# A change to a kernel

A Trainium2 kernel in raw Bass. Each change is traced through the code before it is run; then its result is given, and at the end why.

## The inputs

From the reference program:

~~~python
D_MODEL = 1024
BATCH = 1
SEQ = 2048
DEPTH = 1
DEC_BATCH = 8
DEC_SEQ = 16
PAST_LEN = 512
CHUNK = 64
QBLOCK = 128
N_HEADS = 8
QK_NOPE = 64
QK_ROPE = 32
V_DIM = 64
Q_LORA = 256
KV_LORA = 256
ROPE_THETA = 10000.0
MLA_WIDTH = N_HEADS * V_DIM
ATTN_SCALE = 1.0 / math.sqrt(QK_NOPE + QK_ROPE)
POOL_WINDOWS = (2, 4, 8, 16)
N_POOL_GROUPS = 4
POOL_WIDTH = D_MODEL - MLA_WIDTH
POOL_GROUP_W = POOL_WIDTH // N_POOL_GROUPS
POOL_HIST = max(POOL_WINDOWS) - 1
IN_WIDTH = Q_LORA + KV_LORA + QK_ROPE + POOL_WIDTH
D_FF = 2816
CONV_W = 3
PLE_DIM = 256
ALPHA = (2 * DEPTH) ** 0.25
BETA = (8 * DEPTH) ** -0.25
LN_EPS = 1e-5
RMS_EPS = 1e-6
NEG = -1e30
kernel_name = "mla_pool_convffn_deepnorm_stream_step"
_drawn_inputs = setup_inputs
def setup_inputs(seed: int = 0) -> dict:
    key = jax.random.key(seed)
    ks = jax.random.split(key, 32)
    f32 = jnp.float32
    nrm = lambda k, shape, std: jax.random.normal(k, shape, f32) * std
    return {
        "x_prompt": nrm(ks[0], (BATCH, SEQ, D_MODEL), 1.0),
        "x_sample": nrm(ks[1], (DEC_BATCH, DEC_SEQ, D_MODEL), 1.0),
        "cache_ckv": nrm(ks[2], (DEPTH, DEC_BATCH, PAST_LEN, KV_LORA), 1.0),
        "cache_krope": nrm(ks[3], (DEPTH, DEC_BATCH, PAST_LEN, QK_ROPE), 1.0),
        "state_pool": nrm(ks[4], (DEPTH, DEC_BATCH, POOL_HIST, POOL_WIDTH), 1.0),
        "state_ffn_conv": nrm(ks[5], (DEPTH, DEC_BATCH, CONV_W - 1, 2 * D_FF), 1.0),
        "p_prompt": nrm(ks[6], (DEPTH, BATCH, SEQ, PLE_DIM), 1.0),
        "p_sample": nrm(ks[7], (DEPTH, DEC_BATCH, DEC_SEQ, PLE_DIM), 1.0),
        "w_in": nrm(ks[8], (DEPTH, D_MODEL, IN_WIDTH), D_MODEL ** -0.5),
        "g_q": 1.0 + nrm(ks[9], (DEPTH, Q_LORA), 0.02),
        "w_q_b": nrm(ks[10], (DEPTH, Q_LORA, N_HEADS * (QK_NOPE + QK_ROPE)), Q_LORA ** -0.5),
        "g_kv": 1.0 + nrm(ks[11], (DEPTH, KV_LORA), 0.02),
        "w_kv_b": nrm(ks[12], (DEPTH, KV_LORA, N_HEADS * (QK_NOPE + V_DIM)), KV_LORA ** -0.5),
        "w_pool": nrm(ks[13], (DEPTH, N_POOL_GROUPS, POOL_GROUP_W, POOL_GROUP_W), POOL_GROUP_W ** -0.5),
        "s_pool": 1.0 + nrm(ks[14], (DEPTH, POOL_WIDTH), 0.02),
        "w_o": nrm(ks[15], (DEPTH, D_MODEL, D_MODEL), BETA * D_MODEL ** -0.5),
        "ln1_g": 1.0 + nrm(ks[16], (DEPTH, D_MODEL), 0.02),
        "ln1_b": nrm(ks[17], (DEPTH, D_MODEL), 0.02),
        "w_up": nrm(ks[18], (DEPTH, D_MODEL, 2 * D_FF), D_MODEL ** -0.5),
        "w_dw": nrm(ks[19], (DEPTH, CONV_W, 2 * D_FF), CONV_W ** -0.5),
        "b_dw": nrm(ks[20], (DEPTH, 2 * D_FF), 0.02),
        "w_down": nrm(ks[21], (DEPTH, D_FF, D_MODEL), BETA * D_FF ** -0.5),
        "w_pg": nrm(ks[22], (DEPTH, D_MODEL, D_MODEL), D_MODEL ** -0.5),
        "w_pe": nrm(ks[23], (DEPTH, PLE_DIM, D_MODEL), BETA * PLE_DIM ** -0.5),
        "ln2_g": 1.0 + nrm(ks[24], (DEPTH, D_MODEL), 0.02),
        "ln2_b": nrm(ks[25], (DEPTH, D_MODEL), 0.02),
    }
def setup_inputs(seed=0):
    import zlib
    import numpy as np
    out = dict(_drawn_inputs(seed))
    spreads = {}
    factors = {'cache_krope': 4.322,
     'g_q': 8.0,
     'g_kv': 2.817,
     's_pool': 8.0,
     'ln1_g': 2.822,
     'ln1_b': 2.811,
     'b_dw': 7.138,
     'ln2_g': 2.847,
     'ln2_b': 2.806}
    for name, (base, spread) in spreads.items():
        noise = np.random.default_rng([zlib.crc32(name.encode()), seed]).standard_normal(out[name].shape)
        drawn = base * np.exp(spread * noise) if base else spread * noise
        out[name] = __import__('jax').numpy.asarray(drawn.astype(out[name].dtype))
    for name, factor in factors.items():
        out[name] = (out[name] * factor).astype(out[name].dtype)
    return out
~~~

## The kernel

This version passes the check below. Parts that the changes do not touch are left out, as marked.

~~~python
from contextlib import ExitStack
import concourse.bass as bass
from concourse import mybir
F32 = mybir.dt.float32
F32R = mybir.dt.float32r
ACT = mybir.ActivationFunctionType
ALU = mybir.AluOpType
AX = mybir.AxisListType
P = 128
D = 1024
KD = D // P
SEQ = 2048
ROWS, NEW, PAST = 8, 16, 512
SAMPLE = ROWS * NEW
TOK = SEQ + SAMPLE
# ... lines 16 to 32 left out
class Arena:
    def __init__(self, nc, ctx, tag):
        self.nc, self.ctx, self.tag = nc, ctx, tag
    def sb(self, name, shape, dt=F32):
        return self.ctx.enter_context(self.nc.sbuf_tensor(f"{self.tag}_{name}", shape, dt))
    def bank(self, name):
        return self.ctx.enter_context(self.nc.psum_tensor(f"{self.tag}_{name}", [P, 512], F32))
    def sem(self, name):
        return self.nc.alloc_semaphore(name=f"{self.tag}_{name}")
def take(eng, met):
    eng.sem_inc(met, 1)
def f32(ap):
    return ap.bitcast(F32)
# ... lines 46 to 71 left out
def project(nc, g, hand, x_pair):
    with ExitStack() as ctx:
        ar = Arena(nc, ctx, "pj")
        sb, bank, sem = ar.sb, ar.bank, ar.sem
# ... lines 76 to 184 left out
        def _(sp):
# ... lines 186 to 195 left out
            def load_x(c, width=CW):
                for k in range(KD):
                    sp.wait_ge(split_lo, x_piece(c, k) - RAW + 1)
                    sp.dma_start(x_from(c, k), g["x_t"][k * P:(k + 1) * P, ds(c * CW, width)])\
                      .then_inc(landed[x_slot(k)], 16)
# ... lines 201 to 548 left out
def heads(nc, g, hand, x_pair):
    assert KEYS // 64 == PAST // 64
    with ExitStack() as ctx:
        ar, ars = Arena(nc, ctx, "hd"), Arena(nc, ctx, "sa")
        sb, sem = ar.sb, ar.sem
# ... lines 554 to 595 left out
        xhi, xlo, first_in = sem("xhi"), sem("xlo"), sem("first_in")
# ... lines 597 to 777 left out
        def _(act):
# ... lines 779 to 787 left out
            def copy(i):
                _, n = UNITS_H[i]
                act.wait_ge(done, i + 1)
                rows, by = (NOPE, SCALE) if n < 8 else (P, 1.0)
                if sample(i):
                    dst = q_s[0:NOPE, n, :]
                else:
                    dst = out[0:rows, ring(i), :]
                    if fills(i):
                        act.wait_ge(stored[ring(i)], 16 * fills(i))
                act.activation(dst, ps[i % H_BANKS][0:rows, 0:width(i)], ACT.Copy, scale=by).then_inc(copied, 1)
# ... lines 799 to 1133 left out
        self.odd = [odd[:, i, :] for i in range(4)]
# ... lines 1135 to 1157 left out
def phase_attend(nc, g):
    with ExitStack() as ctx:
        hand = Handover(nc, ctx)
# ... lines 1161 to 1168 left out
        odd = ar.sb("odd", [P, 4, SEQ], F32R)
# ... lines 1170 to 1176 left out
def attend(nc, g, pre):
    with ExitStack() as ctx:
        ar = Arena(nc, ctx, "at")
        sb, bank, sem = ar.sb, ar.bank, ar.sem
# ... lines 1181 to 1351 left out
        def _(act):
# ... lines 1353 to 1376 left out
            def opening(c):
# ... lines 1378 to 1498 left out
        def _(pe):
# ... lines 1500 to 1521 left out
            def turn(s):
# ... lines 1523 to 1559 left out
            def values(i):
# ... lines 1561 to 1564 left out
                if kt == 0:
                    pe.wait_ge(split_lo, piece(h, PIECES.index(("v", 0))))
# ... lines 1567 to 1598 left out
    pass
TT = TOK // P
# ... lines 1601 to 1607 stand in the diff
        ar = Arena(nc, ctx, "mx")
        sb, bank, sem = ar.sb, ar.bank, ar.sem
# ... lines 1610 to 1631 left out
        sig, prod, summed = sem("sig"), sem("prod"), sem("summed")
        powered = sem("powered")
        st_x, st_y = sem("st_x"), sem("st_y")
        W = pre.pieces + [(rest_hi[:, n, :], rest_lo[:, n, :]) for n in range(7)] + [pre.final]
# ... lines 1636 to 1642 stand in the diff
        idle_m = [m_raw[:, u].rearrange("p k t -> p (k t)") for u in range(2)]
        ahead_raw = {"A11": idle_m[0][:, H[0]], "A12": idle_m[0][:, H[1]], "S1": idle_m[1][:, H[0]],
# ... lines 1645 to 1652 stand in the diff
        slot = [pre.slot(n) for n in range(len(W))]
        def wait_piece(eng, n):
# ... lines 1655 to 1659 left out
        def _(sp):
            sp.sem_inc(st_x, 48)
            sp.sem_inc(st_y, 16)
# ... lines 1663 to 1675 left out
            def load_x(t, u):
                sp.dma_start(x_raw[:, u, :], g["x"][ds(t * P, P), :]).then_inc(x_in[u], 16)
# ... lines 1678 to 1689 left out
            def store_y(t):
                sp.wait_ge(summed, at(t, 1, 0))
                sp.dma_start(g["y0"][ds(t * P, P), :], gate).then_inc(st_y, 16)
# ... lines 1693 to 1746 left out
        def _(pool):
# ... lines 1748 to 1799 left out
            pool.wait_ge(ahead_in["A11"], 16)
            pool.wait_ge(ahead_in["S1"], 16)
            pool.wait_ge(resid, at(TT - 2, 2, 1))
            pool.tensor_tensor(a["S3"], a["A11"], a["S1"], ALU.subtract).then_inc(ahead_sum, 1)
            pool.wait_ge(ahead_sum, 1)
            pool.wait_ge(ahead_in["A22"], 16)
            pool.tensor_tensor(a["S1"], a["S1"], a["A22"], ALU.add).then_inc(ahead_sum, 1)
            pool.wait_ge(ahead_sum, 2)
            pool.tensor_tensor(a["S2"], a["S1"], a["A11"], ALU.subtract).then_inc(ahead_sum, 1)
            form(TT - 2)
            normalise(TT - 1, 0)
            pool.wait_ge(ahead_in["A12"], 16)
            pool.wait_ge(ahead_sum, 3)
            pool.tensor_tensor(a["S4"], a["A12"], a["S2"], ALU.subtract).then_inc(ahead_sum, 1)
            for name in AHEAD_POOL:
                pool.wait_ge(ahead_hi, AHEAD_HIGHS.index(name) + 1)
# ... lines 1816 to 1821 stand in the diff
                act.sem_inc(s, 2 * n)
            def weight(n):
# ... lines 1824 to 1834 left out
            def split_ahead(name):
                if name in AHEAD_SUMS:
                    act.wait_ge(ahead_sum, AHEAD_SUMS.index(name) + 1)
                else:
                    act.wait_ge(ahead_in[name], 16)
                act.wait_ge(mixed, at(TT - 1, 1, 0))
                act.activation(ahead[name][0], ahead_raw[name], ACT.Copy).then_inc(ahead_hi, 1)
# ... lines 1842 to 1878 left out
        def _(dve):
# ... lines 1880 to 1886 left out
            def residual(t, u, fill):
# ... lines 1888 to 1890 left out
                for i in range(2):
                    dve.scalar_tensor_tensor(work[:, u, H[i]], x_raw[:, u, H[i]], ALPHA, ps_m[i][:, :], ALU.mult,
                                             ALU.add).then_inc(resid, 1)
            def statistics(t, u):
# ... lines 1895 to 1901 left out
                dve.tensor_scalar(var_eps[:, u:u + 1], mv[:, u, 1:2], LN_EPS, None, ALU.add).then_inc(eps, 1)
# ... lines 1903 to 1906 left out
            def shift(t, u):
                dve.wait_ge(scaled, at(t, 1, 0))
                dve.tensor_tensor(work[:, u, :], work[:, u, :], ln_b, ALU.add).then_inc(shifted, 1)
# ... lines 1910 to 1916 left out
            def output(t, u):
                for i in range(2):
# ... lines 1919 to 1921 left out
                    dve.tensor_tensor(gate[:, H[i]], gate[:, H[i]], ps_e[i][:, :], ALU.mult).then_inc(prod, 1)
                dve.wait_ge(prod, at(t, 2, 1))
                dve.scalar_tensor_tensor(gate, work[:, u, :], ALPHA, gate, ALU.mult, ALU.add).then_inc(summed, 1)
# ... lines 1925 to 1940 left out
            with dve.Fori(0, 8) as it:
# ... lines 1942 to 1948 stand in the diff
            output(TT - 1, 0)
        @block.tensor
        def _(pe):
            for s, n in ((mixed, 1), (emb, 1), (turned, 2), (gated, 1)):
                pe.sem_inc(s, 2 * n)
# ... lines 1954 to 1967 left out
            def embed(t, u, first=False):
# ... lines 1969 to 1971 left out
                pe.wait_ge(prod, at(t - 1, 2, 1))
# ... lines 1973 to 1977 left out
            def turn(t, u):
# ... lines 1979 to 2018 left out
BLOCKS = (6, 6, 5)
FIRST = (0, 6, 12)
# ... lines 2021 to 2023 left out
PRODUCTS = 7
A11, A12, S2, S1, S3, S4, A22 = range(PRODUCTS)
B11, B21, T2, T1, T3, B22, T4 = range(PRODUCTS)
# ... lines 2027 to 2029 left out
PAIRS_F = FT // 2
LAST = PAIRS_F - 1
# ... lines 2032 to 2041 left out
def token_slot(hand, odd, j):
    if j in (B11, B21):
        return tuple(flat(t)[:, j * XW:(j + 1) * XW] for t in (hand.hi, hand.lo))
    at0 = (0 if j == T2 else 2) * XW
    return flat(odd)[:, at0:at0 + XW], flat(odd)[:, at0 + XW:at0 + 2 * XW]
def operand_rows(g, b, j):
    name, c, width = {B11: ("q_t", 0, 3), B21: ("q_t", 1, 3), B22: ("q_t", 2, 3),
                      T2: ("x1_t", 0, 4), T1: ("x1_t", 1, 4), T3: ("x1_t", 2, 4), T4: ("x1_t", 3, 4)}[j]
    rows = g[name].rearrange("a t -> (a t)").rearrange("(n p c) -> p n c", p=P, c=width * TILE_X)
    return rows[:, FIRST[b]:FIRST[b] + BLOCKS[b], c * TILE_X:(c + 1) * TILE_X]
# ... lines 2052 to 2059 stand in the diff
        ar = Arena(nc, ctx, "ff")
        sb, bank, sem = ar.sb, ar.bank, ar.sem
        w = [weight_slot(w_first, hand, j) for j in range(PRODUCTS)]
        w_raw = sb("w_raw", [P, PRODUCTS + 1, CW])
        x_own = sb("x_own", [P, 6, XW], F32R)
        x_sets = [token_slot(hand, odd, j) for j in (B11, B21, T2, T1)] \
            + [(x_own[:, 2 * n, :], x_own[:, 2 * n + 1, :]) for n in range(3)]
        d_own = sb("d_own", [P, 2, CW], F32R)
        last_odd = odd[:, 3, :]
# ... lines 2069 to 2090 left out
        raw_in = {j: sem(f"raw_in{j}") for j in (A11, A12, S1)}
        sums_in = {j: sem(f"sums_in{j}") for j in SUMS}
# ... lines 2093 to 2099 stand in the diff
        xhi, xlo_dve, xlo_pool = sem("xhi"), sem("xlo_dve"), sem("xlo_pool")
        prod, copied, joined = sem("prod"), sem("copied"), sem("joined")
# ... lines 2102 to 2110 left out
        H = (slice(0, 512), slice(512, 1024))
        def per_f(b, f, per, k):
            return (b * FT + f + 2) * per + k + 1
# ... lines 2114 to 2182 left out
        def _(sp):
            def load_up(b, f, pf, par, at_f, roles):
                for j in roles:
                    nb, nf = following(b, f, -2 if j == A22 else -1)
                    sp.wait_ge(*low_done(nb, nf, j))
                    if nb == 0 and b == 0:
                        take(sp, met)
                        sp.wait_ge(combined, sum_n(nb, nf, {A22: 1, A12: 3}.get(j, 2)))
                        if j == S1 and not (isinstance(f, int) and f == 1):
                            take(sp, met)
                            sp.wait_ge(sums_out[S1], 16 * (f - 1))
# ... lines 2194 to 2206 left out
            def store_sums(f, roles):
                for j in roles:
                    sp.wait_ge(combined, sum_n(0, f, SUMS.index(j)))
                    if not isinstance(f, int):
                        take(sp, met)
                    sp.dma_start(kept(f, j), w_raw[:, j, :]).then_inc(sums_out[j], 16)
            def load_sums(b, f, roles):
                for j in roles:
                    nb, nf = following(b, f, -1)
                    sp.wait_ge(*low_done(nb, nf, j))
# ... lines 2217 to 2223 left out
            def load_down(b, p, at_d, m):
                if m > 0:
                    sp.wait_ge(dlo, down_n(b, p, m - 1))
                elif isinstance(p, int) and p == 0:
                    sp.wait_ge(dlo, down_n(b - 1, LAST, 3))
                else:
                    sp.wait_ge(dlo, down_n(b, p - 1, 3))
                take(sp, met)
                sp.dma_start(d_raw[:, :], piece(at_d, m // 2, CW * (m % 2), CW)).then_inc(d_in, 16)
            def load_x(b, j):
                if b > 0:
                    sp.wait_ge(prod, per_f(b - 1, FT - 1, PRODUCTS, j))
                dst = f32(x_sets[j][1][:, 0:BLOCKS[b] * TILE_X]).rearrange("p (n c) -> p n c", c=TILE_X)
# ... lines 2237 to 2247 stand in the diff
                        here = hist[:, :, 2 * i + s, :]
                        if out:
                            there = g["conv_s"].rearrange("p (s q i) r t -> p s q i (r t)", s=2, i=2)[:, s, :, i, :]
                            sp.dma_start(there, here).then_inc(st_c, 16)
# ... lines 2252 to 2254 left out
            def next_loads(b, f, p, par, at_next, roles):
                nb, nf = following(b, f, 2)
                if nb == 3:
                    return
                for j in roles:
                    if j in SUMS and nb > 0:
# ... lines 2261 to 2294 stand in the diff
            for b in range(3):
                even_loads(b, 0, 0, 2, (-1, 12))
                if b == 0:
                    sp.dma_start(ln_g[:, :], g["ln2_g"]).then_inc(ln_in, 16)
                    sp.dma_start(ln_b[:, :], g["ln2_b"]).then_inc(ln_in, 16)
# ... lines 2300 to 2313 stand in the diff
                odd_loads(b, FT - 1, LAST, 1, (9, 10))
            sp.wait_ge(carried, per_f(2, FT - 1, 2, 1))
            sp.dma_start(g["conv_p"].rearrange("p (s f) t -> p s f t", s=2), carry[:, :, :, :]).then_inc(st_c, 16)
# ... lines 2317 to 2328 stand in the diff
                if j in POOL_W[b]:
                    pool.wait_ge(whi, split_n(b, f, j))
                    pool.tensor_tensor(w[j][1], w_raw[:, j, :], f32(w[j][0]), ALU.subtract).then_inc(wlo_pool, 1)
            def combine(b, f, pf, par, ops=range(4)):
                pb, pf_ = following(b, f, -1)
                def stored(j):
                    if not (isinstance(f, int) and f == 1):
                        pool.wait_ge(sums_out[j], 16 * (f - 1))
                a11, a12, s1, a22 = w_raw[:, A11, :], w_raw[:, A12, :], w_raw[:, S1, :], raw22(par)
                s2, s3, s4 = w_raw[:, S2, :], w_raw[:, S3, :], w_raw[:, S4, :]
                if 0 in ops:
                    pool.wait_ge(combined, sum_n(pb, pf_, 3))
                    pool.wait_ge(raw_in[A11], 16 * (b * FT + f + 1))
                    pool.wait_ge(raw_in[S1], 16 * (b * FT + f + 1))
                    pool.wait_ge(*low_done(pb, pf_, S3))
                    stored(S3)
                    pool.tensor_tensor(s3, a11, s1, ALU.subtract).then_inc(combined, 1)
                    pool.wait_ge(combined, sum_n(b, f, 0))
                    pool.wait_ge(raw_in22[par], 16 * (b * PAIRS_F + pf + 1))
                    pool.tensor_tensor(s1, s1, a22, ALU.add).then_inc(combined, 1)
                    pool.wait_ge(combined, sum_n(b, f, 1))
                    pool.wait_ge(*low_done(pb, pf_, S2))
                    stored(S2)
                    pool.tensor_tensor(s2, s1, a11, ALU.subtract).then_inc(combined, 1)
                if 3 in ops:
                    pool.wait_ge(combined, sum_n(b, f, 2))
                    pool.wait_ge(raw_in[A12], 16 * (b * FT + f + 1))
                    pool.wait_ge(*low_done(pb, pf_, S4))
                    stored(S4)
                    pool.tensor_tensor(s4, a12, s2, ALU.subtract).then_inc(combined, 1)
# ... lines 2359 to 2363 left out
            def tokens(b, roles):
                w_ = BLOCKS[b] * TILE_X
                for j in roles:
                    hi, lo = (t[:, 0:w_] for t in x_sets[j])
                    pool.wait_ge(xhi, PRODUCTS * b + j + 1)
                    pool.tensor_tensor(lo, f32(lo), f32(hi), ALU.subtract).then_inc(xlo_pool, 1)
# ... lines 2370 to 2378 left out
            def scale(b, tiles):
                for t in tiles:
                    pool.wait_ge(centred, FIRST[b] + t + 1)
                    pool.tensor_tensor(y[t], y[t], ln_g[:, :], ALU.mult).then_inc(scaled, 1)
# ... lines 2383 to 2391 stand in the diff
                    if not (isinstance(f, int) and f == FT - 2):
                        combine(0, f + 2, p + 1, 0, (3,))
                else:
                    if not (isinstance(f, int) and f == 0):
                        down_lows(b, p - 1, (3,))
                    weight_low(b, f + 1, S3)
                    if not at_end(b, p):
                        down_lows(b, p, (0,))
                    weight_low(b, f + 1, S4)
            def odd(b, f, p):
                nb, nf = following(b, f, 1)
                down_lows(b, p, (0, 1, 2) if at_end(b, p) else (1, 2))
# ... lines 2404 to 2412 stand in the diff
                if b > 0:
                    down_lows(b - 1, LAST, (3,))
                    tokens(b, POOL_X)
# ... lines 2416 to 2429 left out
            down_lows(2, LAST, (3,))
# ... lines 2431 to 2436 left out
        def _(act):
            for s, n in ((copied, 4), (carried, 2)):
# ... lines 2439 to 2445 stand in the diff
                    if j == A22:
                        act.wait_ge(raw_in22[par], 16 * (b * PAIRS_F + pf + 1))
                        raw = raw22(par)
                    elif j in (A11, A12):
                        act.wait_ge(raw_in[j], 16 * (b * FT + f + 1))
                    elif b == 0:
                        act.wait_ge(combined, sum_n(b, f, SUMS.index(j)))
                    else:
                        act.wait_ge(sums_in[j], 16 * ((b - 1) * FT + f + 1))
                    nb, nf = following(b, f, -1)
                    act.wait_ge(prod, per_f(nb, nf, PRODUCTS, j))
                    act.activation(w[j][0], raw, ACT.Copy).then_inc(whi, 1)
            def down_highs(b, p, parts):
                for m in parts:
                    act.wait_ge(d_in, 16 * (down_n(b, p, m) - 4))
                    if at_end(b, p):
                        act.wait_ge(prod, per_f(2, FT - 1, PRODUCTS, A12 if m < 2 else S2))
# ... lines 2463 to 2465 left out
            def tokens(b, roles):
                w_ = BLOCKS[b] * TILE_X
                for j in roles:
                    act.wait_ge(x_in[j], 16 * (b + 1))
                    hi, lo = (t[:, 0:w_] for t in x_sets[j])
                    act.activation(hi, f32(lo), ACT.Copy).then_inc(xhi, 1)
            def copy(b, f, par, k):
                s, right, j = ((0, 0, A11), (0, 1, S2), (1, 1, S3), (1, 0, A22))[k]
                pb, pf = following(b, f, -1)
                if k == 0:
                    act.wait_ge(joined, per_f(pb, pf, 4, 0))
                else:
                    act.wait_ge(conv, per_f(pb, pf, 4, 1 if s == 0 else 3))
                act.wait_ge(prod, per_f(b, f, PRODUCTS, j))
                if k == 0:
                    act.activation(first[:, 0:HALVES[b]], ps_x[par][:, 0:HALVES[b]], ACT.Copy).then_inc(copied, 1)
                    return
                for dst, src, _ in halves_of(b, s, right, ps_x[par]):
                    op = act.activation(dst, src, ACT.Copy)
                op.then_inc(copied, 1)
            def carry_in(b, f, p, i, s):
                pb, pf = following(b, f, -1)
                at_f = slice(f, f + 1) if isinstance(f, int) else ds(f, 1)
                act.wait_ge(conv, per_f(pb, pf, 4, 1 if s == 0 else 3))
                act.wait_ge(carried, per_f(pb, pf, 2, s))
# ... lines 2491 to 2500 left out
            def begin(b, f, p, i, s):
# ... lines 2502 to 2504 left out
                act.wait_ge(joined, per_f(b, f, 4, 3))
                if s == 1:
                    act.wait_ge(copied, per_f(b, f, 4, 3))
                nb, nf = following(b, f, -1)
                if s == 0:
                    act.wait_ge(hlo, done_n(nb, nf))
                else:
                    act.wait_ge(mul, done_n(nb, nf))
# ... lines 2513 to 2518 left out
            def finish_up(b, f, p, i, par):
                nb, nf = following(b, f, 1)
# ... lines 2521 to 2527 left out
            def activate(b, f, p, i):
                act.wait_ge(conv, per_f(b, f, 4, 1))
                a = cv[0][:, 0:BLOCKS[b] * P]
                act.activation(a, a, ACT.Silu).then_inc(silu, 1)
            def product_hi(b, f, p, i):
                act.wait_ge(mul, done_n(b, f))
                if at_end(b, p):
                    act.wait_ge(prod, per_f(2, FT - 1, PRODUCTS, A11))
# ... lines 2536 to 2538 left out
            def centre(b, tiles):
                for t in tiles:
                    act.wait_ge(offs, FIRST[b] + t + 1)
                    act.activation(y[t], y[t], ACT.Identity, scale=rstd[:, t:t + 1],
                                   bias=offset[:, t:t + 1]).then_inc(centred, 1)
# ... lines 2544 to 2562 stand in the diff
                if before is not None:
# ... lines 2564 to 2592 stand in the diff
                act.wait_ge(const_in, 16)
                period(b, 1, 0, 1, (b, 0, 0, 0, 0), centring=((4,), (5,)) if b else None)
                period(b, 2, 1, 0, (b, 1, 0, 1, 1))
                period(b, 3, 1, 1, (b, 2, 1, 0, 0))
                with act.Fori(0, LAST - 2) as q:
                    period(b, 2 * q + 4, q + 2, 0, (b, 2 * q + 3, q + 1, 1, 1))
                    period(b, 2 * q + 5, q + 2, 1, (b, 2 * q + 4, q + 2, 0, 0))
                period(b, FT - 2, LAST, 0, (b, FT - 3, LAST - 1, 1, 1))
                period(b, FT - 1, LAST, 1, (b, FT - 2, LAST, 0, 0), x_next=b < 2)
            finish_up(2, FT - 1, LAST, 1, 1)
            down_highs(2, LAST, (3,))
            activate(2, FT - 1, LAST, 1)
            product_hi(2, FT - 1, LAST, 1)
            centre(2, range(BLOCKS[2]))
        @block.vector
        def _(dve):
            for s, n in ((conv, 4), (joined, 4)):
# ... lines 2610 to 2616 stand in the diff
            def weights(b, f, roles, par=None):
                for j in roles:
                    if j in POOL_W[b]:
                        continue
                    raw = raw22(par) if j == A22 else w_raw[:, j, :]
                    dve.wait_ge(whi, split_n(b, f, j))
                    dve.tensor_tensor(w[j][1], raw, f32(w[j][0]), ALU.subtract).then_inc(wlo_dve, 1)
            def tokens(b, roles):
                w_ = BLOCKS[b] * TILE_X
                for j in roles:
                    hi, lo = (t[:, 0:w_] for t in x_sets[j])
                    dve.wait_ge(xhi, PRODUCTS * b + j + 1)
                    dve.tensor_tensor(lo, f32(lo), f32(hi), ALU.subtract).then_inc(xlo_dve, 1)
            def join(b, f, par, k):
                s, right, bank, j, c = ((0, 0, ps_z, A12, 0), (0, 1, ps_y, S1, 1), (1, 1, ps_y, S3, 2),
                                        (0, 1, ps_z, S4, 2))[k]
                dve.wait_ge(prod, per_f(b, f, PRODUCTS, j))
                dve.wait_ge(copied, per_f(b, f, 4, c))
                if k == 3:
                    dve.wait_ge(joined, per_f(b, f, 4, 1))
                if k == 0:
                    pb, pf = following(b, f, -1)
                    dve.wait_ge(conv, per_f(pb, pf, 4, 1))
# ... lines 2640 to 2642 left out
            def convolve(b, f, p, i, s):
# ... lines 2644 to 2647 left out
                for k in (1, 0):
                    if k == 0:
                        dve.wait_ge(conv, per_f(b, f, 4, 2 * s))
# ... lines 2651 to 2657 left out
            def gate(b, f, p, i):
                z, v = (t[:, 0:BLOCKS[b] * P] for t in cv)
                dve.wait_ge(silu, b * FT + f + 1)
                dve.wait_ge(conv, per_f(b, f, 4, 3))
# ... lines 2662 to 2666 left out
            def add(b, p, t):
                dve.wait_ge(down, per_pair(b, p, 1, t))
                if t == 0:
                    dve.wait_ge(added, per_pair(b, p - 1, 2, 2 * BLOCKS[b] - 1))
                for i in range(2):
                    dve.tensor_tensor(y[t][:, H[i]], y[t][:, H[i]], ps_d[2 * (t % 2) + i][:, :], ALU.add)\
                       .then_inc(added, 1)
            def statistics(b, t):
                n = FIRST[b] + t + 1
                dve.wait_ge(added, per_pair(b, LAST, 2, 2 * t + 1))
# ... lines 2677 to 2682 left out
                dve.tensor_scalar(var_eps[:, t:t + 1], mv[:, t, 1:2], LN_EPS, None, ALU.add).then_inc(eps, 1)
            def shift(b, t):
                dve.wait_ge(scaled, FIRST[b] + t + 1)
                dve.tensor_tensor(y[t], y[t], ln_b[:, :], ALU.add).then_inc(shifted, 1)
            def period(b, f, par, before, adds=None, x_next=False, after_last=False, shifts=((), (), (), ())):
# ... lines 2688 to 2690 left out
                nb, nf = following(b, f, 1)
                more = nb < 3
                if before is not None:
                    convolve(*before, 0)
# ... lines 2695 to 2700 stand in the diff
                join(b, f, par, 0)
                if before is not None:
                    hidden_low(*before)
                shift_tiles(1)
# ... lines 2705 to 2740 stand in the diff
                dve.wait_ge(const_in, 16)
                period(b, 1, 1, (b, 0, 0, 0), shifts=((), (), (0, 1), (2, 3)) if b else none)
                period(b, 2, 0, (b, 1, 0, 1), adds=(b, 0), shifts=((4,), (5,), (), ()) if b else none)
                period(b, 3, 1, (b, 2, 1, 0))
                with dve.Fori(0, LAST - 2) as q:
                    period(b, 2 * q + 4, 0, (b, 2 * q + 3, q + 1, 1), adds=(b, q + 1))
                    period(b, 2 * q + 5, 1, (b, 2 * q + 4, q + 2, 0))
                period(b, FT - 2, 0, (b, FT - 3, LAST - 1, 1), adds=(b, LAST - 1) if b < 2 else None)
                period(b, FT - 1, 1, (b, FT - 2, LAST, 0), x_next=b < 2)
# ... lines 2750 to 2764 left out
        def _(pe):
            pe.sem_inc(prod, 2 * PRODUCTS)
            pe.sem_inc(down, BLOCKS[0])
            def multiply(b, f, par, roles, opening=False):
                hw = HALVES[b]
                pb, pf = following(b, f, -1)
# ... lines 2771 to 2780 stand in the diff
                    elif j == A12:
                        pe.wait_ge(joined, per_f(pb, pf, 4, 3))
                    elif j == S2:
                        pe.wait_ge(copied, per_f(b, f, 4, 0))
                    elif j == S1:
                        pe.wait_ge(joined, per_f(pb, pf, 4, 2))
                    elif j == S3:
                        pe.wait_ge(copied, per_f(b, f, 4, 1))
                    elif j == S4:
                        pe.wait_ge(joined, per_f(b, f, 4, 0))
                    else:
                        pe.wait_ge(copied, per_f(b, f, 4, 2))
                    bank = {A12: ps_z, S4: ps_z, S1: ps_y}.get(j, ps_x[par])[:, 0:hw]\
                        .rearrange("p (t c) -> p t c", c=HT)
                    w_hi, w_lo = w[j]
                    x_hi, x_lo = (t[:, 0:BLOCKS[b] * TILE_X].rearrange("p (t k c) -> p t k c", k=HALF_K, c=HT)
                                  for t in x_sets[j])
                    for k in range(HALF_K):
                        cols = slice(k * P, (k + 1) * P)
                        mm = product(pe, bank, (w_hi[:, cols], w_lo[:, cols]), (x_hi[:, :, k, :], x_lo[:, :, k, :]),
                                     k == 0 and j in (A11, A12, S1, S4), k == HALF_K - 1, skip_group_check=True)
                    mm.then_inc(prod, 1)
            def downs(b, p):
# ... lines 2804 to 2806 left out
                for t in range(BLOCKS[b]):
# ... lines 2808 to 2814 left out
                            mm = product(pe, ps_d[2 * (t % 2) + i][:, :], (h[s][0][:, cols], h[s][1][:, cols]),
                                         d[2 * s + i], s == 0, s == 1)
# ... lines 2817 to 2826 stand in the diff
                    downs(b, q)
                    multiply(b, 2 * q + 2, 0, after_downs)
                    multiply(b, 2 * q + 3, 1, range(PRODUCTS))
                multiply(b, FT - 2, 0, before_downs)
                if b < 2:
                    downs(b, LAST - 1)
                multiply(b, FT - 2, 0, after_downs)
                multiply(b, FT - 1, 1, range(PRODUCTS))
# ... lines 2835 to 2929 left out
~~~

## The check

Each version is built for the chip and then run in the instruction-level simulator with its race detector on. The run must end, and the outputs must be finite and agree with the reference within bounds. A version can fail by a data race, a semaphore race, a deadlock, NaN or inf, wrong values, a read of memory that it has not written, or a refusal by the build. The simulator fills memory that was never written with NaN and refuses most reads of bytes that still belong to an earlier tile.

## Change 1, to the kernel above

~~~diff
--- before.py
+++ after.py
@@ -1601,7 +1601,7 @@
 LN_EPS = 1e-5
 AHEAD_W = ("A11", "A12", "S2", "S1", "S3", "S4", "A22")
 AHEAD_SUMS = ("S3", "S1", "S2", "S4")
-AHEAD_HIGHS = ("A11", "A12", "A22", "S3", "S1", "S2", "B11", "B21", "S4")
+AHEAD_HIGHS = ("A11", "A12", "A22", "S3", "S1", "S2", "B11", "B21", "S4", "T2", "T1")
 AHEAD_POOL = ("S3", "S1", "S2")
 def mix(nc, g, pre, hand, odd, x_in_ffn):
     with ExitStack() as ctx:
@@ -1636,7 +1636,7 @@
         W_O, W_E, W_G = W[0:KD], W[KD:KD + 2], W[KD + 2:]
         H = (slice(0, 512), slice(512, 1024))
         ahead_in = {name: sem(f"ahead_in_{name}") for name in ("A11", "A12", "S1", "A22")}
-        ahead_in |= {"B11": x_in_ffn[B11], "B21": x_in_ffn[B21]}
+        ahead_in |= {"B11": x_in_ffn[B11], "B21": x_in_ffn[B21], "T2": x_in_ffn[T2], "T1": x_in_ffn[T1]}
         ahead_hi, ahead_sum = sem("ahead_hi"), sem("ahead_sum")
         ahead_pool, ahead_dve = sem("ahead_pool"), sem("ahead_dve")
         formed, ahead_out = sem("formed"), sem("ahead_out")
@@ -1645,8 +1645,8 @@
                      "A22": idle_m[1][:, H[1]], "S3": x_raw[:, 1, H[0]], "S2": x_raw[:, 1, H[1]],
                      "S4": x_raw[:, 0, H[0]]}
         ahead = {name: weight_slot(pre.w_first, hand, j) for j, name in enumerate(AHEAD_W)}
-        ahead |= {"B11": token_slot(hand, odd, B11), "B21": token_slot(hand, odd, B21)}
-        ahead_raw |= {name: f32(ahead[name][1]) for name in ("B11", "B21")}
+        ahead |= {name: token_slot(hand, odd, j) for name, j in (("B11", B11), ("B21", B21), ("T2", T2), ("T1", T1))}
+        ahead_raw |= {name: f32(ahead[name][1]) for name in ("B11", "B21", "T2", "T1")}
         quarters = x1_t.rearrange("p (h s k c) -> p h s k c", h=2, s=2, c=HT)
         def m_pair(t):
             return (pre.m1_hi, pre.m1_lo) if isinstance(t, int) and t == 1 else (m_hi[:, :, :], m_lo[:, :, :])
@@ -1816,6 +1816,9 @@
                 pool.tensor_tensor(ahead[name][1], ahead_raw[name], f32(ahead[name][0]), ALU.subtract)\
                     .then_inc(ahead_pool, 1)
             form(TT - 1)
+            pool.wait_ge(ahead_hi, AHEAD_HIGHS.index("T1") + 1)
+            pool.tensor_tensor(ahead["T1"][1], ahead_raw["T1"], f32(ahead["T1"][0]), ALU.subtract)\
+                .then_inc(ahead_pool, 1)
         @block.scalar
         def _(act):
             for s, n in ((thi, 2), (tcopy, 2), (sig, 2)):
@@ -1942,7 +1945,7 @@
                 step(2 * it, 0, it + 1)
                 step(2 * it + 1, 1, it + 2)
             lows(TT - 1)
-            for name in ("A11", "A12", "A22", "B11", "B21", "S4"):
+            for name in ("A11", "A12", "A22", "B11", "B21", "S4", "T2"):
                 dve.wait_ge(ahead_hi, AHEAD_HIGHS.index(name) + 1)
                 dve.tensor_tensor(ahead[name][1], ahead_raw[name], f32(ahead[name][0]), ALU.subtract)\
                    .then_inc(ahead_dve, 1)
@@ -2052,8 +2055,8 @@
 SUMS = (S3, S1, S2, S4)
 POOL_W = ((), (S3, S4), (S3, S4))
 DVE_W = tuple(tuple(j for j in range(PRODUCTS) if j not in POOL_W[b]) for b in range(3))
-POOL_X = (T1, T3, T4)
-DVE_X = (T2, B22)
+POOL_X = (T1, T4)
+DVE_X = (B11, B21, T2, T3, B22)
 def ffn(nc, g, hand, w_first, odd, x_in):
     assert sum(BLOCKS) == TT
     with ExitStack() as ctx:
@@ -2093,7 +2096,7 @@
         sums_out = {j: sem(f"sums_out{j}") for j in SUMS}
         raw_in22 = [sem("raw_in22_0"), sem("raw_in22_1")]
         d_in = sem("d_in")
-        y_in, st_y, st_c = sem("y_in"), sem("st_y"), sem("st_c")
+        y_in, st_y, st_c = sem("y_in"), [sem(f"st_y{t}") for t in range(BLOCKS[0])], sem("st_c")
         combined, whi = sem("combined"), sem("whi")
         wlo_dve, wlo_pool = sem("wlo_dve"), sem("wlo_pool")
         dhi, dlo = sem("dhi"), sem("dlo")
@@ -2237,11 +2240,13 @@
                 sp.dma_start(dst, operand_rows(g, b, j)).then_inc(x_in[j], 16)
             def load_y(b, t):
                 r = (FIRST[b] + t) * P
+                if b > 0:
+                    sp.wait_ge(st_y[t], 16 * b)
                 sp.dma_start(y[t], g["y0"][r:r + P, :]).then_inc(y_in, 16)
             def store_y(b, t):
                 r = (FIRST[b] + t) * P
                 sp.wait_ge(shifted, FIRST[b] + t + 1)
-                sp.dma_start(g["y"][r:r + P, :], y[t]).then_inc(st_y, 16)
+                sp.dma_start(g["y"][r:r + P, :], y[t]).then_inc(st_y[t], 16)
             def hist_dmas(out):
                 for s in range(2):
                     for i in range(2):
@@ -2261,34 +2266,46 @@
                         load_sums(nb, nf, (j,))
                     elif j not in (S2, S3, S4):
                         load_up(nb, nf, p + 1 if nb == b else 0, par, at_next, (j,))
-            def even_loads(b, f, p, at_next, at_d):
+            def even_loads(b, f, p, at_next, at_d, turning=False):
+                next_loads(b, f, p, 0, at_next, () if b == 0 else (A11, A22))
+                load_down(b, p, at_d, 0)
+                if turning:
+                    for t in (2, 3):
+                        load_y(b, t)
                 if b == 0:
                     store_sums(f + 1, (S3, S1, S2))
-                next_loads(b, f, p, 0, at_next, (A11, A22))
-                load_down(b, p, at_d, 0)
-                if b == 0:
+                    next_loads(b, f, p, 0, at_next, (A11, A22))
                     store_sums(f + 1, (S4,))
-                next_loads(b, f, p, 0, at_next, (S2, A12, S1, S3))
+                next_loads(b, f, p, 0, at_next, (A12, S2, S1, S3))
+                if turning:
+                    for t in range(4, BLOCKS[b - 1]):
+                        store_y(b - 1, t)
+                    for t in range(4, BLOCKS[b]):
+                        load_y(b, t)
                 load_down(b, p, at_d, 1)
                 next_loads(b, f, p, 0, at_next, (S4,))
-            def odd_loads(b, f, p, at_next, at_d):
+            def odd_loads(b, f, p, at_next, at_d, turning=False):
                 turn = isinstance(f, int) and f == FT - 1
                 load_down(b, p, at_d, 2)
-                if b == 0 and not turn:
-                    store_sums(f + 1, (S3, S1, S2))
                 for j in range(PRODUCTS):
                     if turn and b < 2:
                         load_x(b + 1, j)
-                    next_loads(b, f, p, 1, at_next, ((A11, A22), (A12,), (S2,), (S1,), (S3,), (S4,), ())[j])
-                    if j == 0 and b == 0 and not turn:
-                        store_sums(f + 1, (S4,))
+                    next_loads(b, f, p, 1, at_next, ((A11, A22), (A12,), (), (), (S2, S1), (S3,), (S4,))[j])
+                    if j == 1 and b == 0 and not turn:
+                        store_sums(f + 1, SUMS)
                     if j == 1:
                         load_down(b, p, at_d, 3)
+                    if turning and j in (4, 5):
+                        for t in (2 * j - 8, 2 * j - 7):
+                            store_y(b - 1, t)
+                if turning:
+                    for t in (0, 1):
+                        load_y(b, t)
             for j in (A11, A12, S1):
                 sp.sem_inc(raw_in[j], 16)
             sp.sem_inc(raw_in22[0], 16)
+            load_x(0, T3)
             load_up(0, 1, 0, 1, 1, (A11, S1, A22, A12))
-            load_x(0, T3)
             load_x(0, B22)
             load_x(0, T4)
             sp.dma_start(taps[:, :, :, :], g["taps"]).then_inc(const_in, 16)
@@ -2300,14 +2317,11 @@
                     hist_dmas(False)
                     for t in range(BLOCKS[0]):
                         load_y(0, t)
-                odd_loads(b, 1, 0, 3, (-1, 12))
+                odd_loads(b, 1, 0, 3, (-1, 12), turning=b > 0)
                 if b > 0:
-                    for t in range(BLOCKS[b - 1]):
-                        store_y(b - 1, t)
-                    sp.wait_ge(st_y, 16 * FIRST[b])
-                    for t in range(BLOCKS[b]):
-                        load_y(b, t)
-                with sp.Fori(0, LAST - 1) as q:
+                    even_loads(b, 2, 1, 4, 6, turning=True)
+                    odd_loads(b, 3, 1, (0, 14), 6)
+                with sp.Fori(0 if b == 0 else 1, LAST - 1) as q:
                     even_loads(b, 2 * q + 2, q + 1, (q, 10), (q, 12))
                     odd_loads(b, 2 * q + 3, q + 1, (q, 14), (q, 12))
                 even_loads(b, FT - 2, LAST, 0, (9, 10))
@@ -2317,12 +2331,14 @@
             hist_dmas(True)
             for t in range(BLOCKS[2]):
                 store_y(2, t)
-            sp.wait_ge(st_y, 16 * TT)
+            for t in range(BLOCKS[0]):
+                sp.wait_ge(st_y[t], 16 * (3 if t < BLOCKS[2] else 2))
             sp.wait_ge(st_c, 16 * 5)
         @block.gpsimd
         def _(pool):
             pool.sem_inc(combined, 3 * 4)
             pool.sem_inc(dlo, 4)
+            pool.sem_inc(xlo_pool, 1)
             pool.memset(power[:, :], -0.5).then_inc(powered, 1)
             pool.wait_ge(powered, 1)
             def weight_low(b, f, j):
@@ -2383,9 +2399,9 @@
             def even(b, f, p):
                 if b == 0:
                     if not (isinstance(f, int) and f == 0):
-                        combine(0, f + 1, p, 1, (0, 1, 2))
                         down_lows(0, p - 1, (3,))
-                        combine(0, f + 1, p, 1, (3,))
+                        pool.wait_ge(prod, per_f(0, f, PRODUCTS, S1))
+                        combine(0, f + 1, p, 1)
                     if not (isinstance(f, int) and f == FT - 2):
                         combine(0, f + 2, p + 1, 0, (0, 1, 2))
                     down_lows(0, p, (0,))
@@ -2404,9 +2420,8 @@
                 if nb < 3:
                     weight_low(nb, nf, S3)
                     weight_low(nb, nf, S4)
-            tokens(0, POOL_X[0:1])
             combine(0, 1, 0, 1)
-            tokens(0, POOL_X[1:])
+            tokens(0, (T4,))
             even(0, 0, 0)
             odd(0, 1, 0)
             for b in range(3):
@@ -2439,7 +2454,7 @@
                 act.sem_inc(s, 2 * n)
             act.sem_inc(whi, 2 * PRODUCTS)
             act.sem_inc(dhi, 4)
-            act.sem_inc(xhi, 2)
+            act.sem_inc(xhi, 4)
             def weights(b, f, roles, pf=None, par=None):
                 for j in roles:
                     raw = w_raw[:, j, :]
@@ -2544,19 +2559,20 @@
             def period(b, f, p, i, before, x_next=False, centring=None):
                 nb, nf = following(b, f, 1)
                 more = nb < 3
+                begins = isinstance(f, int) and f == 0
                 if before is not None:
                     finish_up(*before)
+                copy(b, f, i, 0)
                 carry_in(b, f, p, i, 0)
                 if before is not None:
                     weights(b, f, (A22,), p, i)
                     activate(*before[:4])
-                copy(b, f, i, 0)
+                if begins:
+                    tokens(b, (T1,) if b else (T3,))
                 if i == 1:
                     down_highs(b, p, (0, 1) if at_end(b, p) else (1,))
                 elif before is not None:
                     down_highs(before[0], before[2], (3,))
-                if b == 0 and isinstance(f, int) and f == 0:
-                    tokens(0, (T1,))
                 if more:
                     weights(nb, nf, (A11,))
                 carry_in(b, f, p, i, 1)
@@ -2564,29 +2580,28 @@
                     product_hi(*before[:4])
                 if more:
                     weights(nb, nf, (A12,))
-                if i == 0 and isinstance(f, int) and f == 0:
-                    tokens(b, (T2, T1, T3, B22, T4) if b else (T3, B22, T4))
+                if begins:
+                    tokens(b, (T3, B22, T4) if b else (B22, T4))
                 copy(b, f, i, 1)
-                if more:
-                    weights(nb, nf, (S2,))
+                if x_next:
+                    tokens(b + 1, (B11,))
                 if centring is not None:
                     centre(b - 1, centring[0])
                 if i == 1:
                     down_highs(b, p, (2,))
+                copy(b, f, i, 2)
                 if more:
-                    weights(nb, nf, (S1,))
+                    weights(nb, nf, (S2,))
+                if x_next:
+                    tokens(b + 1, (B21,))
+                if more:
+                    weights(nb, nf, (S1, S3))
+                if x_next:
+                    tokens(b + 1, (T2,))
                 if centring is not None:
                     centre(b - 1, centring[1])
-                if x_next:
-                    tokens(b + 1, (B11,))
-                copy(b, f, i, 2)
-                if more:
-                    weights(nb, nf, (S3,))
-                if x_next:
-                    tokens(b + 1, (B21,))
                 if i == 0 and not at_end(b, p):
                     down_highs(b, p, (0,))
-            tokens(0, (T2,))
             act.wait_ge(cleared, 1)
             for b in range(3):
                 period(b, 0, 0, 0, (b - 1, FT - 1, LAST, 1, 1) if b else None, centring=((0, 1), (2, 3)) if b else None)
@@ -2610,7 +2625,7 @@
                 dve.sem_inc(s, 2 * n)
             dve.sem_inc(added, 2 * BLOCKS[0])
             dve.sem_inc(wlo_dve, 2 * PRODUCTS)
-            dve.sem_inc(xlo_dve, 2)
+            dve.sem_inc(xlo_dve, 3)
             dve.sem_inc(hlo, 1)
             dve.sem_inc(mul, 1)
             dve.memset(carry[:, :, :, :], 0.0).then_inc(cleared, 1)
@@ -2695,6 +2710,8 @@
                     convolve(*before, 1)
                     gate(*before)
                     weights(b, f, (S4, A22), par)
+                if b == 0 and isinstance(f, int) and f == 0:
+                    tokens(0, (T3,))
                 if more:
                     weights(nb, nf, (A11,))
                 shift_tiles(0)
@@ -2705,36 +2722,41 @@
                 if more:
                     weights(nb, nf, (A12,))
                 if after_last:
+                    tokens(b, (T3,))
                     for t in range(BLOCKS[b - 1]):
                         add(b - 1, LAST, t)
                         statistics(b - 1, t)
                         if t == 1:
-                            tokens(b, (T2,))
-                        if t == 3:
                             tokens(b, (B22,))
                 if b == 0 and isinstance(f, int) and f == 0:
                     tokens(0, (B22,))
-                if more:
-                    weights(nb, nf, (S2,))
                 join(b, f, par, 1)
-                if more:
-                    weights(nb, nf, (S1,))
                 if x_next:
                     tokens(b + 1, (B11,))
                 join(b, f, par, 2)
                 shift_tiles(2)
                 if more:
+                    weights(nb, nf, (S2,))
+                if par == 0:
+                    if adds is not None and isinstance(adds[1], int) and adds[1] == 0:
+                        dve.wait_ge(y_in, 16 * (FIRST[b] + BLOCKS[b]))
+                    if adds is not None:
+                        add(*adds, 0)
+                    weights(nb, nf, (S1,))
+                    if adds is not None:
+                        add(*adds, 1)
                     weights(nb, nf, (S3,))
+                    if adds is not None:
+                        for t in range(2, BLOCKS[b]):
+                            add(*adds, t)
                 if x_next:
                     tokens(b + 1, (B21,))
-                if adds is not None:
-                    if isinstance(adds[1], int) and adds[1] == 0:
-                        dve.wait_ge(y_in, 16 * (FIRST[b] + BLOCKS[b]))
-                    for t in range(BLOCKS[b]):
-                        add(*adds, t)
                 join(b, f, par, 3)
+                if more and par == 1:
+                    weights(nb, nf, (S1, S3))
+                if x_next:
+                    tokens(b + 1, (T2,))
                 shift_tiles(3)
-            tokens(0, (T2,))
             for b in range(3):
                 none = ((), (), (), ())
                 period(b, 0, 0, (b - 1, FT - 1, LAST, 1) if b else None, after_last=b > 0)
@@ -2771,10 +2793,10 @@
                 qb, qf = following(b, f, -2)
                 for j in roles:
                     if opening:
-                        if j in (T1, T3, T4):
-                            pe.wait_ge(xlo_pool, 3 * b + (T1, T3, T4).index(j) + 1)
+                        if j in POOL_X:
+                            pe.wait_ge(xlo_pool, len(POOL_X) * b + POOL_X.index(j) + 1)
                         else:
-                            pe.wait_ge(xlo_dve, 4 * b + (B11, B21, T2, B22).index(j) + 1)
+                            pe.wait_ge(xlo_dve, len(DVE_X) * b + DVE_X.index(j) + 1)
                     pe.wait_ge(*low_done(b, f, j))
                     if j == A11:
                         pe.wait_ge(copied, per_f(qb, qf, 4, 3))
@@ -2817,10 +2839,10 @@
                     mm.then_inc(down, 1)
             before_downs, after_downs = (A11, A12, S2, S1, S3), (S4, A22)
             for b in range(3):
-                multiply(b, 0, 0, (A11, A12), opening=True)
+                multiply(b, 0, 0, (A11, A12, S2), opening=True)
                 if b > 0:
                     downs(b - 1, LAST)
-                multiply(b, 0, 0, (S2, S1, S3, S4, A22), opening=True)
+                multiply(b, 0, 0, (S1, S3, S4, A22), opening=True)
                 multiply(b, 1, 1, range(PRODUCTS))
                 with pe.Fori(0, LAST - 1) as q:
                     multiply(b, 2 * q + 2, 0, before_downs)
~~~

### Trace

1. The diff in order.
 - `AHEAD_HIGHS`, `ahead_in`, `ahead`, `ahead_raw`: T2 and T1 join the early splits; their slots are in `odd`, counted on `ahead_hi`.
 - Pool and DVE tails of `mix`: Pool forms T1's low, DVE forms T2's.
 - `POOL_X`, `DVE_X`: T3 moves to DVE; B11 and B21 are listed.
 - `st_y` becomes six semaphores; `load_y` waits on `st_y[t]`, `store_y` increments it.
 - SP: `even_loads` and `odd_loads` are reordered and gain `turning`; the one wait for all stores goes; the loop starts at 1 for b > 0.
 - Pool: `xlo_pool` starts at 1; `even` for b = 0 waits for product S1, then does a whole `combine`; only T4 is split at the start.
 - Act: `xhi` starts at 4; `copy` 0, tokens, S2, S1 and S3 move.
 - DVE: `xlo_dve` starts at 3; weights S1 and S3 are interleaved with the adds; T2 and T3 are placed.
 - PE: waits use the lengths of `POOL_X` and `DVE_X`; S2 of a new block comes before `downs`.

2. Does each token count still name its operand? `range(PRODUCTS)` gives B11=0, B21=1, T2=2, T1=3, T3=4, B22=5, T4=6. Four splits are done in `mix`, so `xhi` starts at 4; T3 gives 5, B22 6, T4 7. Act's next block does B11, B21, T2 in the last period, then T1, T3, B22, T4: 8 to 14. On DVE, 3 + T3 + B22 = 5, and block 1's B11 waits for 5·1+0+1 = 6, its next increment. On Pool, 1 + T4 = 2, and T1 of block 1 waits for 2+0+1 = 3. All agree.

3. Who writes T2 and T1 before `mix` reads them? `ffn` issued no load for either for block 0 in the passing code, yet split both after `x_in`; so their loads are issued earlier, into the `[1]` halves. Act's call list over `AHEAD_HIGHS` is left out, and so is any other use of T2's and T1's high halves during `mix`. With XW = 6·256 = 1536, T2 covers columns 0..3071 of `odd` and T1 3072..6143, so `last_odd` at 6144 is not touched. The printed lines show no fault here.

4. Can new tokens overwrite operands PE still reads? `load_x(b + 1, j)` waits for `prod` of `(b, FT-1, j)`, and Act's `tokens` waits for `x_in[j]`, so the high half is overwritten only after PE's last product with it. The low follows `xhi`. T2 at the end of the last period is covered by that.

5. Does Act's earlier `copy(b, f, i, 0)` break a count or lock? `finish_up(*before)` precedes it, as in the old order. It waits for `joined` 0 of the previous period and product A11 of this one; A11 needs its low, formed a period before, and a copy two periods back. `carry_in`, A22 and `activate` are not needed by product A11. It closes.

6. Block turn, PE order: `multiply(b, 0, 0, (A11, A12, S2), opening=True)` then `downs(b - 1, LAST)`. S2 needs `copied` 0 of (b, 0), and T2's low, which DVE makes at the end of (b-1, FT-1). Act's T2 needs SP to pass `load_down(..., 3)`, whose `dlo` for part 2 follows Act's part 2, placed before. No cycle. `downs` then needs part 3 from Pool, whose first work there is `down_lows(b - 1, LAST, (3,))`. Closes.

7. Turn stores on SP in `odd_loads(1, 1, 0, turning=True)`: j = 4 gives tiles 0, 1; j = 5 gives 2, 3. DVE's period (1, 1) shifts (0, 1) after join 2 and (2, 3) after join 3. The S2, S1 and S3 loads ahead of these stores need lows of (1, 2): S2 and S1 on DVE, S3 on Pool. With `par == 1` DVE forms S1 before `shift_tiles(3)`. No wait runs backwards. Then `load_y(1, 0)` and `load_y(1, 1)` wait for `st_y[0]` and `st_y[1]` >= 16, met by block 0's stores; the Trainium skill's DMA page says the full 16 means that all data landed.

8. Next, `even_loads(1, 2, 1, 4, 6, turning=True)`. SP's order is: A11 and A22 for f = 4; `load_down` part 0; `load_y(1, 2)`, `load_y(1, 3)`; `next_loads(b, f, p, 0, at_next, (A12, S2, S1, S3))`; only then `store_y(0, 4)`, `store_y(0, 5)`, `load_y(1, 4)`, `load_y(1, 5)`. Before the four-role call `y_in` can reach 16·(6+4) = 160.

9. What does the S1 load there wait for? `following(1, 2, 2)` is (1, 4); `j in SUMS and nb > 0` sends it to `load_sums(1, 4, (S1,))`. That takes `following(b, f, -1)` = (1, 3) and does `sp.wait_ge(*low_done(1, 3, S1))`. `POOL_W[1] = (S3, S4)`, so S1's low is DVE's. `low_done`'s body is left out; its name and use guard the single raw buffer `w_raw[:, S1, :]`, which DVE's low for f = 3 still reads.

10. Where does DVE form the low of (1, 3, S1)? In `period(b, 2, 0, ..., adds=(b, 0), ...)` for b = 1. It follows `if par == 0:`, where the first act is `dve.wait_ge(y_in, 16 * (FIRST[b] + BLOCKS[b]))` = 16·(6+6) = 192, because `adds[1]` is the int 0. Next come `add(*adds, 0)` and then `weights(nb, nf, (S1,))`. No other call forms (1, 3, S1).

11. Can anything else raise `y_in` from 160 to 192? Its only increments are in `load_y`. Tiles 4 and 5 of block 1 are loaded by SP alone, after the S1 wait. `sp.Fori(0 if b == 0 else 1, ...)` comes later still. So SP waits for DVE's S1 low, and DVE waits for two loads that SP has yet to issue. Both are in-order streams. The old DVE code had `weights` S2, S1, S3 all before its `y_in` wait, and the old SP loaded all of y before `even_loads(b, 2, ...)`; each side of the old order is gone.

12. Is block 0 hit earlier by the same shape? There all six `load_y(0, t)` come before `odd_loads(0, 1, ...)`, so 96 arrives before DVE's period 2. No cycle.

13. Block 0's sums: Pool's `even` waits for product S1 of (0, f), then `combine(0, f + 1)`; SP's `load_down(0)` precedes the stores and waits for `dlo` of part 3, done by Pool before that `combine`. Product S1 of f needs weights made the period before. For odd trips `store_sums(f + 1, SUMS)` waits for the combine that `even` starts for f + 2, and S4's part is in its `(3,)` call. No cycle appears in the printed lines.

14. Last waits of SP on `st_y[t]`: 16·3 for t < 5, 16·2 for t = 5. Blocks of 6, 6, 5 give exactly that.

15. Weighing: the token counts, the slot reuse and the store counts hold. The cycle in steps 8 to 11 does not depend on timing: at b = 1, f = 2, SP stands at the low of (1, 3, S1) with `y_in` at most 160, and DVE stands at 192 before forming it. PE, Act and Pool then run out of work behind them. The forecast is a deadlock in the second token block.

Verdict before the run: it deadlocks (chance of passing: 4 in 100).

### Result

The version deadlocked.

~~~text
DeadlockException: Deadlock detected!
simulate(): machine quiescent with 31 timeline(s) still parked — deadlock:
  core 0 I-16030: parked on SemWait { wait: SyncWait { sync_type: semaphore, id: 219, ant_name: Some("ff_wlo_dve"), wait_mode: sem_ge_imm, wait_value: Some(180), wait_reg: None }, receive_overhead_ns: 0 }
  core 0 I-17027: parked on SemWait { wait: SyncWait { sync_type: semaphore, id: 221, ant_name: Some("ff_dhi"), wait_mode: sem_ge_reg, wait_value: None, wait_reg: Some("Pool_tmp_17024") }, receive_overhead_ns: 35 }
  core 0 I-18124: parked on SemWait { wait: SyncWait { sync_type: semaphore, id: 236, ant_name: Some("ff_down"), wait_mode: sem_ge_imm, wait_value: Some(78), wait_reg: None }, receive_overhead_ns: 8 }
  core 0 I-20260: parked on SemWait { wait: SyncWait { sync_type: semaphore, id: 209, ant_name: Some("ff_y_in"), wait_mode: sem_ge_imm, wait_value: Some(192), wait_reg: None }, receive_overhead_ns: 11 }
  core 0 I-22730: parked on SemWait { wait: SyncWait { sync_type: semaphore, id: 237, ant_name: Some("ff_added"), wait_mode: sem_ge_reg, wait_value: None, wait_reg: Some("PE_tmp_22727") }, receive_overhead_ns: 29 }
[cut]
~~~

## Trying a fix

Steps 8 to 11 found it: `ff_y_in` 192 is DVE's wait; `ff_wlo_dve` 180 is likely SP's for (1, 3, S1), past the printed `low_done`. The message is cut. Tiles 4 and 5 must precede the S1 load; moving them keeps DVE's interleaved adds.

~~~diff
--- before.py
+++ after.py
@@ -2277,5 +2277,4 @@
                     next_loads(b, f, p, 0, at_next, (A11, A22))
                     store_sums(f + 1, (S4,))
-                next_loads(b, f, p, 0, at_next, (A12, S2, S1, S3))
                 if turning:
                     for t in range(4, BLOCKS[b - 1]):
@@ -2283,4 +2282,5 @@
                     for t in range(4, BLOCKS[b]):
                         load_y(b, t)
+                next_loads(b, f, p, 0, at_next, (A12, S2, S1, S3))
                 load_down(b, p, at_d, 1)
                 next_loads(b, f, p, 0, at_next, (S4,))
~~~

DVE shifts tiles 4 and 5 in `shift_tiles(0)` and `shift_tiles(1)` of period (b, 2), before its `y_in` wait, and needs only weights of f = 3 there, already loaded. SP can then store, reload and bring `y_in` to 192, or 272 for block 2. No count changes. The remaining risk is a fault later in block 1 or 2 that the deadlock hid, such as in the interleaved adds or the last period; none shows in the printed lines. Chance of passing: 77 in 100.

The patched version gave wrong values.

~~~text
output 0 (1, 2048, 1024): relative error 4.467e-01 (under 2e-2 is asked for); farthest at (0, 1130, 240): 7.4459228515625 for -5.318872451782227
output 1 (8, 16, 1024): relative error 5.526e-01 (under 2e-2 is asked for); farthest at (7, 2, 171): -2.999429225921631 for 7.07205867767334
output 2 (1, 1, 2048, 256): relative error 1.701e-06 (under 2e-2 is asked for); farthest at (0, 0, 1141, 156): 9.478623390197754 for 9.478696823120117
output 3 (1, 1, 2048, 32): relative error 5.964e-07 (under 2e-2 is asked for); farthest at (0, 0, 834, 2): -4.0017876625061035 for -4.0017924308776855
output 4 (1, 1, 15, 512): relative error 5.918e-07 (under 2e-2 is asked for); farthest at (0, 0, 6, 60): -2.704932689666748 for -2.7049367427825928
output 5 (1, 1, 2, 5632): relative error 4.733e-06 (under 2e-2 is asked for); farthest at (0, 0, 0, 1171): -2.338637113571167 for -2.338693618774414
[cut]
~~~

### A second try, on top of the first

The first fault is gone: the run ends, and wrong values it hid show. Output 5 is right; it is the carry of block 2, so the up products that reach it, including f = 4 loaded with `at_next` 4, hold. Outputs 0 and 1 pass through the down weights. The old loop began at q = 0 with `at_d` `(q, 12)`, so pair 1 used `(0, 12)`. The peeled calls pass 6. By the printed offsets, two units per item and six per trip, pair 1 starts at 12; the left-out `piece` likely reads a bare 6 as another place. Only blocks 1 and 2 use these calls: row 1130 is tile 8, in block 1, and the sample is tile 16, in block 2. The repair must restore `(0, 12)` in both calls, since parts 0 and 1 load in one and 2 and 3 in the other.

~~~diff
--- before.py
+++ after.py
@@ -2320,6 +2320,6 @@
                 odd_loads(b, 1, 0, 3, (-1, 12), turning=b > 0)
                 if b > 0:
-                    even_loads(b, 2, 1, 4, 6, turning=True)
-                    odd_loads(b, 3, 1, (0, 14), 6)
+                    even_loads(b, 2, 1, 4, (0, 12), turning=True)
+                    odd_loads(b, 3, 1, (0, 14), (0, 12))
                 with sp.Fori(0 if b == 0 else 1, LAST - 1) as q:
                     even_loads(b, 2 * q + 2, q + 1, (q, 10), (q, 12))
~~~

Both calls now name what the loop's q = 0 trip named, and an integer first entry is already used in `(-1, 12)`, `(9, 10)` and `(0, 14)`. Order, counts and space stay as they ran. The up place 4 is left, because output 5 agrees with it. The remaining risk is a second cause of wrong values in `y` or in the down path that looks the same, since the message is cut and `piece` is not printed. Chance of passing: 90 in 100.

The patched version passed the check.

The last run confirms both repairs; the patched version was not run on a chip. The patches cure both faults and give up only the place of the A12, S2, S1 and S3 loads before the last tiles of y. How `piece` reads 6 was a guess at left-out lines, not shown by the run. The first try's "needs only weights of f = 3" is false: `weights(b, f, (S4, A22), par)` handles f = 2 before those shifts. Its "none shows in the printed lines" is false too: the bare `6` in the peeled calls stood against the loop's `(q, 12)` in the printed diff. Its "printed `low_done`" is wrong as well, since only the calls of `low_done` are printed and its body is left out.

## Why change 1 failed

The rule comes from the code: each engine's stream is in order, so two streams that each wait for what the other issues later never move. Before the change, neither SP's reloads of y nor DVE's S1 low stood behind the other's wait.

The second fault has another rule, also from the code: when a trip of a loop is peeled, each argument must name the place that the loop variable gave it. The old loop's first trip gave pair 1's down weights a tuple place, and the peeled calls gave a bare number. The order of waits was sound by then, so the run ended with wrong values and no race or deadlock reported.

A chip would hang too on the first fault (not run): the Trainium skill's page on hangs lists an unsatisfiable set of waits as a cause.

The trace in hindsight. The forecast of a deadlock was right. Steps 8 to 11 decided it, and they hold. Step 3 used a left-out `XW` and inferred who loads T2 and T1; step 9 read `low_done` by name, which the message supports. Steps 12 and 13 are borne out, since block 0 finished. Steps 2 and 14 are supported by the patched version, which passed. The trace never tested the last arguments of the peeled calls. The second run shows that they held a second fault, and the last run passed with `(0, 12)` in both calls, while `4` and `(0, 14)` stayed.

To carry over. When a wait, or the work that another stream awaits, changes its place in an in-order stream, list what each stream must pass before issuing what the other awaits, using the real counts; here the wait for all of y came before a low that SP awaited. When a trip is peeled, put the loop variable's value for that trip into every argument of the peeled calls and compare.
